# A change to a kernel

A Trainium2 kernel in raw Bass. Each change is traced through the code before it is run; then its result is given, and at the end why.

## The inputs

From the reference program:

~~~python
D_MODEL = 1024
BATCH = 1
SEQ = 256
DEPTH = 2
DEC_BATCH = 8
DEC_SEQ = 8
PAST_LEN = 2048
PAGE_SIZE = 128
N_MEM = 256
D_A = 512
K_A = 31
D_B = 1024
K_B = 4
H_B = 8
BW_B = D_B // H_B
LRU_C = 8.0
D_C = 512
H_C = 4
DH_C = D_C // H_C
N_BRANCH = 3
D_IN = 2 * D_A + 2 * D_B + D_C + N_BRANCH * D_MODEL
SPLITS = (2 * D_A, 2 * D_A + D_B, 2 * D_A + 2 * D_B, 2 * D_A + 2 * D_B + D_C)
D_FF = 2816
N_EXPERTS = 8
TOP_K = 2
D_FF_E = 2816
N_DENSE = (DEPTH + 1) // 2
N_MOE = DEPTH // 2
ALPHA = (2.0 * DEPTH) ** 0.25
BETA = (8.0 * DEPTH) ** -0.25
LN_EPS = 1e-5
kernel_name = 'hybrid_conv_rglru_memxattn_decoder_step'
~~~

The reference program's inputs, by name, type and shape:

~~~text
x_prompt: float32 [1, 256, 1024]
x_sample: float32 [8, 8, 1024]
state_conv_a: float32 [2, 8, 30, 512]
state_conv_b: float32 [2, 8, 3, 1024]
state_rglru: float32 [2, 8, 1024]
cache_mem_k: float32 [2, 8, 256, 4, 128]
cache_mem_v: float32 [2, 8, 256, 4, 128]
mem_prompt: float32 [1, 256, 1024]
w_in: float32 [2, 1024, 6656]
b_in: float32 [2, 6656]
w_conv_a: float32 [2, 31, 512]
b_conv_a: float32 [2, 512]
ln_a_g: float32 [2, 512]
ln_a_b: float32 [2, 512]
w_a_out: float32 [2, 512, 1024]
w_conv_b: float32 [2, 4, 1024]
b_conv_b: float32 [2, 1024]
w_rg_a: float32 [2, 8, 128, 128]
b_rg_a: float32 [2, 1024]
w_rg_x: float32 [2, 8, 128, 128]
b_rg_x: float32 [2, 1024]
lru_lambda: float32 [2, 1024]
w_b_out: float32 [2, 1024, 1024]
w_mem_kv: float32 [2, 1024, 1024]
w_c_out: float32 [2, 512, 1024]
w_mix_out: float32 [2, 1024, 1024]
ln1_g: float32 [2, 1024]
ln1_b: float32 [2, 1024]
w_ff_gate: float32 [1, 1024, 2816]
w_ff_up: float32 [1, 1024, 2816]
w_ff_down: float32 [1, 2816, 1024]
w_router: float32 [1, 1024, 8]
b_router: float32 [1, 8]
w_e_gate: float32 [1, 8, 1024, 2816]
w_e_up: float32 [1, 8, 1024, 2816]
w_e_down: float32 [1, 8, 2816, 1024]
ln2_g: float32 [2, 1024]
ln2_b: float32 [2, 1024]
~~~

## The kernel

This version passes the check below. Parts that the changes do not touch are left out, as marked.

~~~python
from contextlib import ExitStack
import concourse.bass as bass
from concourse import mybir
F32 = mybir.dt.float32
F32R = mybir.dt.float32r
I32 = mybir.dt.int32
U32 = mybir.dt.uint32
ALU = mybir.AluOpType
ACT = mybir.ActivationFunctionType
AX = mybir.AxisListType
P = 128
DEPTH = 2
D = 1024
KT = D // P
SEQ, DEC, DSEQ = 256, 8, 8
NSAMP = DEC * DSEQ
T = SEQ + NSAMP
TOK = [0, 128, T - 128]
DUP = 64
N_MEM = 256
D_A, K_A = 512, 31
D_B, K_B = 1024, 4
D_C, H_C = 512, 4
JA, JB, JC = D_A // P, D_B // P, D_C // P
D_IN = 2 * D_A + 2 * D_B + D_C + 3 * D
D_FF = 2816
FT = D_FF // P
# ... lines 28 to 31 left out
ALPHA = (2.0 * DEPTH) ** 0.25
EPS = 1e-5
QSCALE = float(P) ** -0.5
LN_STEPS = len(TOK)
# ... lines 36 to 38 left out
SPLITS = 3
AHEAD = 2
UNIT = 1024
SBUF_FIRST, SBUF_END = 16512, 229344
# ... lines 43 to 48 stand in the diff
SEG_B = K_B - 1 + DSEQ
LEN_A = K_A - 1 + SEQ + DEC * SEG_A
LEN_B = K_B - 1 + SEQ + DEC * SEG_B
# ... lines 52 to 60 left out
CHUNKS = [[2 * j, 2 * j + 1] for j in range(5)] + [[FT // 2 - 1]]
NJ = len(CHUNKS)
POSITIONS = []
for _j, _pairs in enumerate(CHUNKS):
# ... lines 65 to 67 left out
NPOS = len(POSITIONS)
# ... lines 69 to 71 left out
MID = 3 * len(CHUNKS[0])
# ... lines 73 to 77 left out
XT_TILES = [(BANK_G, 0, 3), (BANK_X, 3, 3), (BANK_U, 6, 2)]
# ... lines 79 to 93 left out
        self.bank, self.use, self.done = bank, use, None
class Plan:
    def __init__(self):
        self.steps = 0
        self.tiles = {}
        self.next_bank = 0
        self.uses = [0] * BANKS
        self.unit_done = []
        self.unit_of = {}
        self.split = {}
    def tile(self, *key, bank=None):
# ... lines 105 to 107 left out
        self.tiles[key] = Tile(bank, self.uses[bank])
        self.uses[bank] += 1
    def step(self, closes=(), unit=None, split=False):
        self.steps += 1
        for key in closes:
            if key not in self.tiles:
                self.tile(*key)
            self.tiles[key].done = self.steps
        if unit is not None:
            self.unit_of[unit] = len(self.unit_done)
            if split:
                self.split[len(self.unit_done)] = len(self.split)
            self.unit_done.append(self.steps)
# ... lines 121 to 131 stand in the diff
def make_plan():
    p = Plan()
    for l in range(DEPTH):
        for n in range(2 * JA):
            p.step([(l, "za", n)], (l, "za", n), split=True)
        p.raw_unit(l, "mem", 0)
        p.raw_unit(l, "mem", 1)
        for n in range(JC):
            p.step([(l, "q", n)], (l, "q", n), split=True)
        for n in range(H_C):
            p.step([(l, "k", n)], (l, "k", n), split=True)
        for m in range(2):
            p.tile(l, "v", m)
        for c in range(4):
            p.step([(l, "v", m) for m in range(2)] if c == 3 else [], (l, "v", c), split=True)
# ... lines 147 to 201 left out
def trunk(nc, x0, x0T, chan, rows, hist, stream, router_w, router_b, experts,
          y, o_a, o_b, o_h, o_k, o_v):
    plan = make_plan()
    n_units = plan.loop_unit
    assert stream.shape[0] == n_units
    with ExitStack() as ctx:
# ... lines 208 to 218 left out
        def sem(name):
            return ctx.enter_context(nc.semaphore(name))
# ... lines 221 to 275 left out
        v, mgh = share(JB * T, ("mgh", KT, T))
# ... lines 277 to 283 left out
        cb = cut(JB * T, JB)
# ... lines 285 to 293 left out
        v, meml, mgl = share(JB * T, ("meml", KT, N_MEM), ("mgl", KT, T))
# ... lines 295 to 310 left out
        hTh, hTl = cut_r("hTh", FT * T, FT), cut_r("hTl", FT * T, FT)
# ... lines 312 to 350 left out
        stats = sb("stats", [P, 3, 2, 6])
        mv = sb("mv", [P, 3, 4])
        lamw = sb("lamw", [P, 6, DEPTH, JB])
# ... lines 354 to 364 left out
        hb_ready, hb_sum = sem("hb_ready"), sem("hb_sum")
        fetch_begun, scatter_begun = sem("fetch_begun"), sem("scatter_begun")
# ... lines 367 to 373 stand in the diff
        sah_ready, sal_ready = sem("sah_ready"), sem("sal_ready")
        hgh_ready, hgl_ready = sem("hgh_ready"), sem("hgl_ready")
        mgh_ready, mgl_ready = sem("mgh_ready"), sem("mgl_ready")
# ... lines 377 to 379 left out
        dhh_ready, dhl_ready = sem("dhh_ready"), sem("dhl_ready")
# ... lines 381 to 391 left out
        eps_ready, bn_done, sa_lin, mg_part = sem("eps_ready"), sem("bn_done"), sem("sa_lin"), sem("mg_part")
# ... lines 393 to 404 left out
        var_ready, std_ready, x_ready = sem("var_ready"), sem("std_ready"), sem("x_ready")
# ... lines 406 to 409 left out
        def tile_of(*key):
            return plan.tiles[key]
        def bank(*key):
            return psum[:, plan.tiles[key].bank, :]
        mem_units = [plan.unit_of[l, "mem", n] for l in range(DEPTH) for n in range(2)]
        def filled(eng, *key):
            eng.wait_ge(mm_done, plan.tiles[key].done)
        def emptied(eng, *key):
            t = plan.tiles[key]
            eng.wait_ge(evac[t.bank], t.use + 1)
        def frees(ins, *key):
            ins.then_inc(evac[plan.tiles[key].bank], 1)
        def take(eng, *key):
            t = plan.tiles[key]
            if t.use:
                eng.wait_ge(evac[t.bank], t.use)
# ... lines 426 to 431 left out
        def parts(eng, *key):
            q = plan.split[plan.unit_of[key]]
            eng.wait_ge(lo_done, q + 1)
            return wh[:, q % SPLITS, :], wl[:, q % SPLITS, :]
        split_steps = [plan.unit_done[u] for u in plan.split]
        def make_hi(act, u):
            q = plan.split[u]
            slot_wait(act, u)
            if q >= SPLITS:
                act.wait_ge(mm_done, split_steps[q - SPLITS])
            act.copy(wh[:, q % SPLITS, :], ring[:, u % SLOTS, :]).then_inc(hi_done, 1)
        def make_lo(dve, u):
            q = plan.split[u]
# ... lines 445 to 450 stand in the diff
        def samp(v):
            return v.rearrange("p (b t) -> p b t", b=DEC)
# ... lines 453 to 459 left out
        def ring_place(m):
            r = RING_ROW[SLOT_OF[m % NPOS]]
            return e_ring[:, (n_units + 2 * r) % SLOTS // 2 if r < SLOTS // 2 else r]
# ... lines 463 to 470 left out
        def expert_lo(dve, m, i=0):
            dve.wait_ge(hi_e, i * NPOS + (m + 1))
            s = SLOT_OF[m % NPOS]
            dve.tensor_tensor(wpl[:, s, :], ring_place(m).rearrange("p u c -> p (u c)"), wph[:, s, :].bitcast(F32),
                              ALU.subtract).then_inc(lo_e, 1)
# ... lines 476 to 487 left out
        def layer_norm_std(act, n):
            act.wait_ge(eps_ready, 1)
            for m, t in enumerate(TURN):
                act.wait_ge(var_ready, 3 * n + m + 1)
                act.activation(mv[:, t, 2:3], mv[:, t, 1:2], ACT.Sqrt, bias=eps_c[:, 0:1])\
                   .then_inc(std_ready, 1)
        block = ctx.enter_context(nc.Block())
        @block.sync
        def _(sp):
            for u in range(n_units):
                if u - SLOTS in plan.split:
                    sp.wait_ge(lo_done, plan.split[u - SLOTS] + 1)
                elif u - SLOTS in mem_units:
                    sp.wait_ge(meml_ready, mem_units.index(u - SLOTS) + 1)
# ... lines 502 to 507 stand in the diff
                  .then_inc(e_full[SLOT_OF[m % NPOS]], 16)
            for m in range(LOAD_AHEAD):
                r = RING_ROW[SLOT_OF[m]]
                if SLOT_OF[m] in SLOT_OF[:m]:
                    sp.wait_ge(lo_e, before_in_slot(m) + 1)
                elif r < SLOTS // 2:
                    for u in (n_units - SLOTS + 2 * r, n_units - SLOTS + 2 * r + 1):
                        sp.wait_ge(lo_done, plan.split[u] + 1)
                else:
                    sp.wait_ge(mm_done, split_steps[-1])
                load(m, 0)
            def expert(i, e, last):
                for m in range(LOAD_AHEAD, last):
                    sp.wait_ge(lo_e, i * NPOS + (before_in_slot(m) + 1))
                    load(m, e + 1 if m >= NPOS else e)
            def free_after(i):
                for m in range(NPOS, NPOS + SPLIT_AHEAD):
                    sp.wait_ge(lo_e, i * NPOS + before_in_slot(m) + 1)
                    sp.sem_inc(e_full[SLOT_OF[m % NPOS]], 16)
# ... lines 527 to 529 left out
            sp.wait_ge(nv_ready, 1)
            nv = sp.value_load(nvi[0:1, 0:1], min_val=NE, max_val=2 * NE)
            with sp.If(nv > NE):
                for m in range(NPOS, NPOS + LOAD_AHEAD):
                    sp.wait_ge(lo_e, (NE - 1) * NPOS + before_in_slot(m) + 1)
                    load(m, 0)
                with sp.Fori(NE, 2 * NE - 1) as i:
# ... lines 537 to 539 left out
            with sp.Else():
                free_after(NE - 1)
            sp.wait_ge(lo_e, nv * NPOS + SPLIT_AHEAD)
            sp.wait_ge(mm_e, nv * NPOS)
            sp.wait_ge(out_moved, nv * 32 + 48)
            for t in TURN:
                for r in range(2):
                    sp.dma_start(outs[:, t, r, :], out_rows[T * r + TOK[t]:T * r + TOK[t] + P])\
# ... lines 548 to 554 stand in the diff
            pool.iota(iota[:], pattern=[[1, CAP]], base=0, channel_multiplier=0,
                      allow_small_or_imprecise_dtypes=True).then_inc(const_ready, 1)
            for t, r0 in enumerate(TOK):
                pool.iota(token[:, t:t + 1], pattern=[[1, 1]], base=r0, channel_multiplier=1,
# ... lines 559 to 564 left out
            for l in range(DEPTH):
                if l:
                    pool.wait_ge(xn_ready, LN_STEPS * 2 * l)
# ... lines 568 to 576 stand in the diff
                    pool.tensor_copy(seg_b(j, 0, K_B - 1), hist_b[:, j]).then_inc(hist_ready, 1)
                pool.memset(ua[:, :, 0:K_A - 1], 0.0).then_inc(hist_ready, 1)
                pool.memset(qpad[:], 0.0).then_inc(hist_ready, 1)
# ... lines 580 to 583 left out
                    pool.wait_ge(x_ready, LN_STEPS * 2 * l)
                pool.dma_start(lnp[:], rows[l, 0:2].partition_broadcast(P)).then_inc(ln_in, 16)
                for n in range(H_C):
# ... lines 587 to 592 stand in the diff
                pool.wait_ge(hist_ready, (l + 1) * HIST)
                for j in range(JA):
                    pool.tensor_copy(tail_a[:, j, 0, :], ua[:, j, SEQ:SEQ + K_A - 1]).then_inc(tails_ready, 1)
# ... lines 596 to 598 left out
                for j in range(JB):
                    emptied(pool, l, "zb", j)
# ... lines 601 to 609 left out
                pool.tensor_copy(tail_h[:, :, 0:1], cb[:, :, SEQ - 1:SEQ]).then_inc(htail_ready, 1)
                pool.tensor_copy(tail_h[:, :, 1:9], cb[:, :, SEQ + DSEQ - 1:T:DSEQ]).then_inc(htail_ready, 1)
                pool.wait_ge(htail_ready, 2 * (l + 1))
                pool.dma_start(o_h[l], tails[:, 216:288]).then_inc(h_out, 16)
                if l == DEPTH - 1:
                    pool.wait_ge(xn_ready, LN_STEPS * (2 * l + 1))
# ... lines 616 to 620 left out
            for t, r in ((0, 0), (1, 0), (2, DUP)):
                pool.dma_start(x_rows[TOK[t] + r:TOK[t] + P], x[r:P, t, :]).then_inc(out_moved, 16)
# ... lines 623 to 646 left out
            pool.dma_start(lnp[:], rows[DEPTH - 1, 2:4].partition_broadcast(P)).then_inc(ln_in, 16)
            for t, r in ((0, 0), (1, 0), (2, DUP)):
                pool.wait_ge(x_ready, LN_STEPS * (2 * DEPTH - 1) + t + 1)
                pool.dma_start(y[TOK[t] + r:TOK[t] + P], x[r:P, t, :]).then_inc(y_out, 16)
            pool.wait_ge(y_out, 48)
            pool.wait_ge(h_out, 16 * DEPTH)
            pool.wait_ge(kv_out, 32 * DEPTH)
            pool.wait_ge(tail_a_out, 16 * DEPTH)
            pool.wait_ge(tail_b_out, 16 * DEPTH)
        @block.scalar
        def _(act):
            def ident_bias(out, in_, bias):
                return act.activation(out, in_, ACT.Identity, bias=bias)
            queue = list(plan.split)
# ... lines 661 to 671 stand in the diff
            def scaled(out, l, name, ln, k):
                return act.activation(out, bank(l, name, k)[:, 0:T], ACT.Identity, scale=col(l, ln + "_g", k),
                                      bias=col(l, ln + "_b", k))
            def made(*key):
                split_for(tile_of(*key).done)
                filled(act, *key)
            for l in range(DEPTH):
                for n in range(JA):
                    if n == 3:
                        for m, u in enumerate(mem_units[2 * l:2 * l + 2]):
# ... lines 682 to 684 left out
                    made(l, "za", 2 * n + 1)
# ... lines 686 to 700 left out
                def exponentials(n):
                    key = (l, "ps", n) if n < 8 else (l, "ss", n - 8)
                    split_for(tile_of(*key).done)
                    act.wait_ge(negmax, 10 * l + SCORES.index(n) + 1)
# ... lines 705 to 778 left out
                split_for(tile_of(l, "ya", 3).done)
# ... lines 780 to 783 left out
                    gates_of(1, n, "ya")
                for n in range(KT):
# ... lines 786 to 792 stand in the diff
                    for k in range(KT):
                        emptied(act, l, "xt", k)
                        act.copy(xTh[:, k], xaff[:, k % 3]).then_inc(xth_ready, 1)
                    for f in range(FT):
                        split_for(tile_of(l, "g", f).done)
                        filled(act, l, "g", f)
                        if f >= 2:
                            emptied(act, l, "g", f - 2)
                        act.activation(dsig[:, f % 2], bank(l, "g", f)[:, 0:T], ACT.Sigmoid).then_inc(dsig_ready, 1)
                        if f:
                            split_for(tile_of(l, "u", f - 1).done)
                            emptied(act, l, "u", f - 1)
                            act.copy(hTh[:, f - 1], dh[:, (f - 1) % 2]).then_inc(dhh_ready, 1)
# ... lines 806 to 812 stand in the diff
                        act.copy(xTh[:, k], xaff[:, k % 3]).then_inc(xth_ready, 1)
                else:
                    for k in range(KT):
                        filled(act, l, "xt", k)
                        frees(scaled(xT[:, k], l, "xt", "ln1", k), l, "xt", k)
            expert_hi(act, 0)
            filled(act, "router")
# ... lines 820 to 823 left out
            def rows_hi(i, n):
                b, k, nk = XT_TILES[n]
                act.wait_ge(xt_done, i * 3 + (n + 1))
                act.copy(xe[:, k:k + nk, HI], psum[:, b, 0:nk * CAP].rearrange("p (k c) -> p k c", k=nk))\
# ... lines 828 to 884 left out
            for m, t in enumerate(TURN):
# ... lines 886 to 888 left out
            layer_norm_std(act, 2 * DEPTH - 1)
        @block.vector
        def _(dve):
            steps = [0]
            def link(ins):
                steps[0] += 1
                ins.then_inc(dve_step, 1)
                dve.wait_ge(dve_step, steps[0])
            def mac(out, in0, scalar, in1):
# ... lines 898 to 915 stand in the diff
                for t in range(4):
                    if t < len(ahead):
                        split_at(*ahead[t])
                    if t < 3:
                        dve.tensor_tensor(v[:, t, :], v[:, t, :], lnp[:, 0, :], ALU.mult).then_inc(xg_ready, 1)
                    if t:
                        dve.wait_ge(xg_ready, 3 * n + t)
                        dve.tensor_tensor(v[:, t - 1, :], v[:, t - 1, :], lnp[:, 1, :], ALU.add)\
                           .then_inc(x_ready, 1)
                dve.wait_ge(x_ready, 3 * (n + 1))
            def turned_lo(l, name, ln, first):
                def low(k):
                    dve.wait_ge(xth_ready, first + k + 1)
                    dve.tensor_tensor(xTl[:, k], xaff[:, k % 3], xTh[:, k].bitcast(F32), ALU.subtract)\
                       .then_inc(xtl_ready, 1)
                for k in range(KT):
                    filled(dve, l, name, k)
                    if k >= 3:
                        dve.wait_ge(xtl_ready, first + k - 2)
                    frees(dve.tensor_scalar(xaff[:, k % 3], bank(l, name, k)[:, 0:T], col(l, ln + "_g", k),
                                            col(l, ln + "_b", k), ALU.mult, ALU.add), l, name, k)
# ... lines 937 to 952 stand in the diff
                   .then_inc(dhl_ready, 1)
            queue = list(plan.split)
            def split_for(step):
                while queue and near(queue[0], step):
# ... lines 957 to 967 stand in the diff
            link(dve.tensor_scalar(lamw[:, 2], lam, -1.0, None, ALU.mult))
            dve.tensor_tensor(lamw[:, 0], lam, lamw[:, 2], ALU.min).then_inc(spl_ask, 1)
            dve.wait_ge(spl_exp, 1)
            link(dve.tensor_scalar(lamw[:, 0], lamw[:, 1], 2.0, None, ALU.add))
            link(dve.reciprocal(lamw[:, 0], lamw[:, 0]))
            link(dve.tensor_tensor(lamw[:, 0], lamw[:, 0], lamw[:, 1], ALU.mult))
            link(dve.tensor_tensor(lamw[:, 3], lamw[:, 0], lamw[:, 0], ALU.mult))
            link(dve.tensor_scalar(lamw[:, 4], lamw[:, 3], 1.0 / 17, 1.0 / 15, ALU.mult, ALU.add))
            for k in (13, 11, 9, 7, 5, 3, 1):
                link(dve.tensor_tensor(lamw[:, 4], lamw[:, 4], lamw[:, 3], ALU.mult))
                link(dve.tensor_scalar(lamw[:, 4], lamw[:, 4], 1.0 / k, None, ALU.add))
            link(dve.tensor_tensor(lamw[:, 4], lamw[:, 4], lamw[:, 0], ALU.mult))
            link(dve.tensor_scalar(lamw[:, 4], lamw[:, 4], 2.0, None, ALU.mult))
            link(dve.tensor_scalar(lamw[:, 2], lamw[:, 2], 0.0, None, ALU.max))
            link(dve.tensor_tensor(lamw[:, 4], lamw[:, 4], lamw[:, 2], ALU.add))
            dve.tensor_scalar(spl[:].rearrange("p (l j) -> p l j", l=DEPTH), lamw[:, 4], -8.0, None, ALU.mult)\
               .then_inc(spl_ready, 1)
            for l in range(DEPTH):
# ... lines 986 to 1002 left out
                for j in range(JA):
                    if j == 3:
                        for n, u in enumerate(mem_units[2 * l:2 * l + 2]):
                            dve.wait_ge(memh_ready, 2 * l + n + 1)
                            dve.tensor_tensor(meml[:, 4 * n:4 * n + 4].rearrange("p a b -> p (a b)"),
                                              ring[:, u % SLOTS, :],
                                              memh[:, 4 * n:4 * n + 4].rearrange("p a b -> p (a b)").bitcast(F32),
                                              ALU.subtract).then_inc(meml_ready, 1)
# ... lines 1011 to 1015 left out
                    dve.scalar_tensor_tensor(out=ua[:, j, K_A - 1:K_A - 1 + SEQ], in0=z[:, 0:SEQ], scalar=b,
                                             in1=sg[:, j, 0:SEQ], op0=ALU.add, op1=ALU.mult).then_inc(glu_done, 1)
# ... lines 1018 to 1084 left out
                for j in range(JA):
                    dve.tensor_scalar(sa[:, j], ca[:, j], col(l, "ln_a_g", j), col(l, "ln_a_b", j),
                                      ALU.mult, ALU.add).then_inc(sa_lin, 1)
# ... lines 1088 to 1103 left out
                def add_gated(br, yk, n, done):
# ... lines 1105 to 1108 left out
                    dve.tensor_tensor(mg[:, n], mg[:, n], part[:, n % 2], ALU.add).then_inc(done, 1)
# ... lines 1110 to 1133 left out
                dve.tensor_tensor_scan(cb.rearrange("p a b -> p (a b)"), aa.rearrange("p a b -> p (a b)"),
                                       ig_flat, 0.0, ALU.mult, ALU.add).then_inc(h_ready, 1)
                dve.wait_ge(h_ready, l + 1)
                split_at(l, "g", 0, 7)
                for n in range(JB):
                    dve.tensor_tensor(gg[:, n], gg[:, n], cb[:, n], ALU.mult).then_inc(hg_ready, 1)
# ... lines 1140 to 1146 left out
                for n in range(KT):
                    split_at(l, "ya", n)
                    add_gated(0, "ya", n, mg_part)
                for n in range(KT):
                    split_at(l, "g", 1, n)
                dve.wait_ge(mg_part, KT * (l + 1))
                def merged_lo(n):
                    dve.wait_ge(mgh_ready, KT * l + n + 1)
                    dve.wait_ge(mg_ready, KT * l + n + 1)
                    dve.tensor_tensor(mgl[:, n], mg[:, n], mgh[:, n].bitcast(F32), ALU.subtract)\
                       .then_inc(mgl_ready, 1)
                for n in range(KT):
                    split_at(l, "yb", n)
                    add_gated(1, "yb", n, mg_ready)
                    if n:
                        merged_lo(n - 1)
# ... lines 1163 to 1173 stand in the diff
                    gain_bias(2 * l, x, [(l, "g", 0), (l, "g", 1), (l, "u", 0)])
                    for f in range(FT):
                        split_at(l, "g", f)
# ... lines 1177 to 1179 left out
                        emptied(dve, l, "g", f)
                        split_at(l, "u", f)
                        filled(dve, l, "u", f)
                        if f >= 2:
                            dve.wait_ge(dhl_ready, f - 1)
                        frees(dve.tensor_tensor(dh[:, f % 2], bank(l, "u", f)[:, 0:T], dlin[:, f % 2], ALU.mult),
                              l, "u", f)
                        emptied(dve, l, "u", f)
# ... lines 1188 to 1196 stand in the diff
                filled(dve, DEPTH - 1, "xt", k)
            gain_bias(2 * DEPTH - 2, x)
# ... lines 1199 to 1207 left out
            filled(dve, "logits")
            for t in range(3):
                ins = dve.tensor_tensor(lg[:, t, :], bank("logits")[:, NE * t:NE * t + NE], brow, ALU.add)
# ... lines 1211 to 1219 left out
            dve.tensor_tensor(gate2[:, :, 0:1], top[:, :, 1:2], top[:, :, 0:1], ALU.subtract).then_inc(top_ready, 1)
# ... lines 1221 to 1249 left out
            dve.tensor_scalar(nvi[:], nmax[:, 1:2], float(NE), None, ALU.add).then_inc(nv_ready, 1)
# ... lines 1251 to 1263 left out
            def rows_chosen(i, chosen):
# ... lines 1265 to 1268 left out
                dve.tensor_scalar(rows_next[0:CAP_B, 1:2], chosen[0:CAP_B, 3:4], float(NO_ROW), None,
                                  ALU.add).then_inc(idx_done, 1)
            def rows_lo(i, n):
                b, k, nk = XT_TILES[n]
# ... lines 1273 to 1276 left out
                dve.tensor_tensor(xe[:, k:k + nk, LO_A], turned[:, :, 0:P], xe[:, k:k + nk, HI_A].bitcast(F32),
                                  ALU.subtract).then_inc(xel_done, 1)
# ... lines 1279 to 1286 left out
            def turn(i, big):
# ... lines 1288 to 1314 left out
                def hidden_lo(j):
# ... lines 1316 to 1321 left out
                    dve.tensor_tensor(hT[:, j // (NJ - 1), 0:nf, LO_A],
                                      psum[:, BANK_T, 0:nf * P].rearrange("p (f c) -> p f c", f=nf),
                                      hT[:, j // (NJ - 1), 0:nf, HI_A].bitcast(F32), ALU.subtract).then_inc(htl_done, 1)
# ... lines 1325 to 1349 left out
                if big:
                    dve.wait_ge(ys_done, i * 2 + 2)
                    for c in range(2):
                        dve.tensor_tensor(ys_b[0:CAP_B, 512 * c:512 * c + 512], psum[0:CAP_B, BANK_DB + c, :],
                                          ys_b[0:CAP_B, 512 * c:512 * c + 512], ALU.add)
# ... lines 1355 to 1358 left out
            for m, t in enumerate(TURN):
                dve.wait_ge(out_scaled, m + 1)
                dve.scalar_tensor_tensor(out=x[:, t, :], in0=x[:, t, :], scalar=ALPHA, in1=outs[:, t, 0, :],
                                         op0=ALU.mult, op1=ALU.add).then_inc(out_first, 1)
                dve.wait_ge(out_first, 2 * m + 1)
# ... lines 1364 to 1370 stand in the diff
            def product(out, lhs, rhs, k, n, **kw):
                return pe.matmul(out, lhs, rhs, start=(k == 0), stop=(k == n - 1), **kw)
            def step(ins):
                ins.then_inc(mm_done, 1)
            def blocks(key, hi, lo, width, kt=KT, unit=None, turned=None):
                h, low = (v.rearrange("p (k n) -> p k n", n=P) for v in (unit or parts(pe, *key)))
                take(pe, *key)
                for k in range(kt):
                    if turned is not None:
                        pe.wait_ge(xtl_ready, turned + k + 1)
                    out = bank(*key)[:, 0:width]
                    pe.matmul(out, h[:, k], hi[:, k], start=(k == 0), stop=False)
# ... lines 1383 to 1402 stand in the diff
                    for k in range(KT):
                        if m == 0:
                            take(pe, l, name, k)
                        ins = pe.transpose(bank(l, name, k)[:, TOK[t]:TOK[t] + P], x[:, t, P * k:P * k + P],
# ... lines 1407 to 1410 left out
            for l in range(DEPTH):
# ... lines 1412 to 1418 left out
                for c in range(4):
                    h, low = parts(pe, l, "v", c)
                    for m in range(2):
                        if c == 0:
                            take(pe, l, "v", m)
                        for k in (2 * c, 2 * c + 1):
                            out, cs = bank(l, "v", m), slice(512 * (k % 2), 512 * (k % 2) + 512)
# ... lines 1426 to 1475 left out
                for br, yk in BRANCHES:
# ... lines 1477 to 1497 left out
                    if br == 2:
                        for h in range(H_C):
                            emptied(pe, l, "o", h)
                    else:
                        pe.wait_ge(sal_ready, JA * (l + 1))
                    hi, lo = (oTh, oTl) if br == 2 else (sah, sal)
                    for n in range(KT):
                        if n % 2 == 0:
                            h, low = parts(pe, l, yk, n // 2)
                        half = slice(512 * (n % 2), 512 * (n % 2) + 512)
                        blocks((l, yk, n), hi, lo, T, kt=4, unit=(h[:, half], low[:, half]))
                    if br == 2:
                        pe.wait_ge(conv_b_done, 4 * (l + 1))
                        for n in range(2 * JB):
                            if n % JB == 0:
                                w = weights(pe, l, "rg", n // JB)
                            take(pe, l, "rg", n)
# ... lines 1515 to 1532 stand in the diff
            for k in range(KT):
                emptied(pe, DEPTH - 1, "xt", k)
                ins = product(bank("router")[0:NE, 0:T], wr[:, k], xT[:, k], k, KT)
            step(ins)
            take(pe, "logits")
            emptied(pe, "router")
            for t, r0 in enumerate(TOK):
                ins = pe.transpose(bank("logits")[:, NE * t:NE * t + NE], lgT[0:NE, r0:r0 + P], ident[0:NE, 0:NE])
            step(ins)
            take(pe, "pos")
# ... lines 1543 to 1556 left out
            def rows_turned(i, n):
                b, k0, nk = XT_TILES[n]
# ... lines 1559 to 1568 left out
            pe.wait_ge(x_ready, LN_STEPS * (2 * DEPTH - 1))
# ... lines 1570 to 1576 left out
            def turn(i, big):
# ... lines 1578 to 1590 left out
                def into(kind, j, b, at, halfway=None):
                    n = len(CHUNKS[j])
                    h, low = split_of(kind, CHUNKS[j][0], n, at)
# ... lines 1594 to 1603 left out
                def into_b(kind, j, b, at):
                    n = len(CHUNKS[j])
                    h, low = split_of(kind, CHUNKS[j][0], n, at)
# ... lines 1607 to 1618 left out
                def down(f, at, hidden):
                    h, low = split_of("down", f, 1, at)
                    for u in range(2):
                        th = hidden[:, 2 * (f % 2) + u]
                        final = f == FT // 2 - 1 and u == 1
                        for c in range(2):
                            cs = slice(512 * c, 512 * c + 512)
# ... lines 1626 to 1650 left out
                with pe.Fori(0, NJ - 2) as j:
                    at, done = i * NPOS + j * MID, i * NJ + j
                    pe.wait_ge(gated_done, done + 1)
                    into("gate", 1, BANK_G, at, lambda: turn_hidden(4, done + 1))
                    if big:
                        pe.wait_ge(idx_done, i + 2)
                        into_b("gate", 1, BANK_X, at)
                        pe.wait_ge(htl_done, done + 1)
# ... lines 1659 to 1661 left out
                    else:
                        pe.wait_ge(htl_done, done + 1)
                    for f in CHUNKS[0]:
                        down(f, at, hT[:, 0])
                last = i * NJ + (NJ - 1)
                pe.wait_ge(gated_done, last)
                into("gate", NJ - 1, BANK_G, begin, lambda: turn_hidden(4, last))
                if big:
                    into_b("gate", NJ - 1, BANK_X, begin)
                    pe.wait_ge(htl_done, last)
# ... lines 1672 to 1674 left out
                else:
                    pe.wait_ge(htl_done, last)
                down(FT // 2 - 3, begin, hT[:, 0])
                pe.wait_ge(gated_done, last + 1)
# ... lines 1679 to 1682 left out
                if big:
                    pe.wait_ge(htl_done, last + 1)
                rows_turned(i + 1, 2)
                if not big:
                    pe.wait_ge(htl_done, last + 1)
# ... lines 1688 to 1719 left out
def kernel(**inputs):
# ... lines 1721 to 1724 left out
    x0 = np.concatenate([a["x_prompt"].reshape(SEQ, D), a["x_sample"].reshape(NSAMP, D)])
# ... lines 1726 to 1748 left out
    cb = r["o_b"].reshape(DEPTH, P, JB, 9, K_B - 1).transpose(0, 3, 4, 2, 1).reshape(DEPTH, 9, K_B - 1, D_B)
    h = r["o_h"].reshape(DEPTH, P, JB, 9).transpose(0, 3, 2, 1).reshape(DEPTH, 9, D_B)
    mk = r["o_k"].transpose(0, 3, 2, 1).reshape(DEPTH, 1, N_MEM, H_C, P)
    mv = r["o_v"].transpose(0, 2, 1, 3).reshape(DEPTH, 1, N_MEM, H_C, P)
# ... lines 1753 to 1755 left out
~~~

## The check

Each version is built for the chip and then run in the instruction-level simulator with its race detector on. The run must end, and the outputs must be finite and agree with the reference within bounds. A version can fail by a data race, a semaphore race, a deadlock, NaN or inf, wrong values, a read of memory that it has not written, or a refusal by the build. The simulator fills memory that was never written with NaN and refuses most reads of bytes that still belong to an earlier tile. The race detector takes semaphore waits and drains, with what follows from them, as order. Queue order serves between TensorE's matmuls and transposes, except in the row-tile case below; on another engine it does not order a compute instruction's write after an earlier compute instruction's read, whatever the distance. It also counts as data races, when nothing orders them, two engines on one PSUM bank and 32-partition quadrant, reads included; two matmuls from different row tiles of one tiling mode into one bank and quadrant; and two Pool instructions in which different Q7 cores both read or both write the same 16 partitions, the cores being counted from each operand's start partition. A wait on an engine's compute instruction covers its earlier compute instructions. Most reads of SBUF or PSUM bytes last written under another tensor's name are refused, padding included.

## Change 1, to the kernel above

~~~diff
--- before.py
+++ after.py
@@ -43,6 +43,7 @@
 BANKS = 8
 TURN = (2, 0, 1)
 MEAN_AFTER = 2
+LAST = 3
 SCORES = [0, 1, 2, 3, 8, 4, 5, 6, 7, 9]
 BRANCHES = [(2, "yc"), (0, "ya"), (1, "yb")]
 SEG_A = K_A - 1 + DSEQ
@@ -121,11 +122,14 @@
     def rows(self, l, name, n_units):
         for n in range(6):
             self.tile(l, name, n)
-        for k in range(n_units - 1):
+        for k in range(n_units - LAST):
             self.step((), (l, name, k), split=True)
         for t in TURN:
-            last = t == TURN[-1]
-            self.step([(l, name, 2 * t), (l, name, 2 * t + 1)], (l, name, n_units - 1) if last else None, split=last)
+            if t == TURN[-1]:
+                for k in range(n_units - LAST, n_units - 1):
+                    self.step((), (l, name, k), split=True)
+            self.step([(l, name, 2 * t), (l, name, 2 * t + 1)],
+                      (l, name, n_units - 1) if t == TURN[-1] else None, split=t == TURN[-1])
     def raw_unit(self, *key):
         self.unit_of[key] = len(self.unit_done)
         self.unit_done.append(self.steps)
@@ -367,7 +371,8 @@
         out_scaled, out_first = sem("out_scaled"), sem("out_first")
         mm_done = sem("mm_done")
         evac = [sem(f"evac{b}") for b in range(BANKS)]
-        x_in, xt_in, par_in = sem("x_in"), sem("xt_in"), sem("par_in")
+        x_in, par_in = sem("x_in"), sem("par_in")
+        xt_in = [sem("xt_in0"), sem("xt_in1")]
         memh_ready, meml_ready = sem("memh_ready"), sem("meml_ready")
         xtl_ready, xn_ready = sem("xtl_ready"), sem("xn_ready")
         oh_ready = sem("oh_ready")
@@ -445,6 +450,8 @@
             dve.wait_ge(hi_done, q + 1)
             dve.tensor_tensor(wl[:, q % SPLITS, :], ring[:, u % SLOTS, :], wh[:, q % SPLITS, :].bitcast(F32),
                                ALU.subtract).then_inc(lo_done, 1)
+        def last_rows(l, name, n_units):
+            return plan.unit_done[plan.unit_of[l, name, n_units - LAST]]
         def near(u, step):
             return (plan.split[u] < sum(done <= step for done in split_steps) + AHEAD and
                     u < sum(done <= step for done in plan.unit_done) + 2 * AHEAD)
@@ -502,6 +509,9 @@
                 elif u >= SLOTS:
                     sp.wait_ge(mm_done, plan.unit_done[u - SLOTS])
                 sp.dma_start(ring[:, u % SLOTS, :], stream[u]).then_inc(slot_full[u % SLOTS], 16)
+                if u == 0:
+                    for k in range(0, KT, 4):
+                        sp.dma_start(cb[:, k:k + 4], x0T[:, k:k + 4]).then_inc(xt_in[k // 4], 16)
             def load(m, e, i=0):
                 first = e * (3 * FT) + unit_at(m % NPOS)
                 sp.dma_start(ring_place(m), experts[bass.ds(first, 2)].rearrange("u p c -> p u c"))\
@@ -548,7 +558,6 @@
                       .then_inc(out_landed[t], 16)
         @block.gpsimd
         def _(pool):
-            pool.dma_start(cb, x0T).then_inc(xt_in, 16)
             pool.dma_start(par[:], chan.rearrange("l p c -> p l c")).then_inc(par_in, 16)
             pool.memset(ones[:], 1.0).then_inc(const_step, 1)
             pool.memset(ident[:], 0.0).then_inc(const_step, 1)
@@ -568,9 +577,6 @@
                 pool.dma_start(small[:], hist[l, :, JA * DEC * (K_A - 1):]).then_inc(hist_small_in, 16)
                 pool.dma_start(gg_flat[:, 0:JA * DEC * (K_A - 1)], hist[l, :, 0:JA * DEC * (K_A - 1)])\
                     .then_inc(hist_in, 16)
-                if l == 0:
-                    for t, r0 in enumerate(TOK):
-                        pool.dma_start(x[:, t, :], x0[r0:r0 + P]).then_inc(x_in, 16)
                 pool.memset(zb[:, :, 0:K_B - 1], 0.0).then_inc(hist_ready, 1)
                 pool.wait_ge(hist_small_in, 16 * (l + 1))
                 for j in range(JB):
@@ -587,6 +593,9 @@
                     emptied(pool, l, "k", n)
                 for n in range(2):
                     emptied(pool, l, "v", n)
+                if l == 0:
+                    for t, r0 in enumerate(TOK):
+                        pool.dma_start(x[:, t, :], x0[r0:r0 + P]).then_inc(x_in, 16)
                 pool.dma_start(o_k[l], kT).then_inc(kv_out, 16)
                 pool.dma_start(o_v[l], vm).then_inc(kv_out, 16)
                 pool.wait_ge(glu_done, 2 * JA * (l + 1))
@@ -661,11 +670,13 @@
             def split_for(step):
                 while queue and near(queue[0], step):
                     make_hi(act, queue.pop(0))
-            for _ in range(SPLITS):
-                make_hi(act, queue.pop(0))
-            act.wait_ge(xt_in, 16)
+            make_hi(act, queue.pop(0))
             for k in range(KT):
+                act.wait_ge(xt_in[k // 4], 16)
                 act.copy(xTh[:, k], cb[:, k]).then_inc(xth_ready, 1)
+                if k == 3:
+                    make_hi(act, queue.pop(0))
+            make_hi(act, queue.pop(0))
             split_for(tile_of(0, "za", 0).done)
             act.wait_ge(spl_ask, 1)
             act.activation(lamw[:, 1], lamw[:, 0], ACT.Exp).then_inc(spl_exp, 1)
@@ -786,7 +797,7 @@
                     split_for(tile_of(l, "yb", n).done)
                     act.wait_ge(mg_ready, KT * l + n + 1)
                     act.copy(mgh[:, n], mg[:, n]).then_inc(mgh_ready, 1)
-                split_for(tile_of(l, "mix", 0).done)
+                split_for(last_rows(l, "mix", KT))
                 layer_norm_std(act, 2 * l)
                 if l % 2 == 0:
                     split_for(tile_of(l, "xt", 0).done)
@@ -806,7 +817,7 @@
                     split_for(tile_of(l, "u", FT - 1).done)
                     emptied(act, l, "u", FT - 1)
                     act.copy(hTh[:, FT - 1], dh[:, (FT - 1) % 2]).then_inc(dhh_ready, 1)
-                    split_for(tile_of(l, "down", 0).done)
+                    split_for(last_rows(l, "down", FT))
                     layer_norm_std(act, 2 * l + 1)
                     for k in range(KT):
                         emptied(act, l, "xt2", k)
@@ -898,18 +909,16 @@
                 return dve.scalar_tensor_tensor(out=out, in0=in0, scalar=scalar, in1=in1, op0=ALU.mult, op1=ALU.add)
             def over(v, n):
                 return v.unsqueeze(1).to_broadcast([P, n, v.shape[-1]])
-            def normalise(n, v):
-                for t in TURN:
-                    for c in range(2):
-                        dve.bn_stats(stats[:, t, c], v[:, t, 512 * c:512 * c + 512]).then_inc(bn_done, 1)
-                for m, t in enumerate(TURN):
-                    dve.wait_ge(bn_done, 6 * n + 2 * m + 2)
-                    dve.bn_aggr(mv[:, t, 0:2], stats[:, t]).then_inc(var_ready, 1)
-                for m, t in enumerate(TURN):
-                    dve.wait_ge(std_ready, 3 * n + m + 1)
-                    link(dve.reciprocal(mv[:, t, 2:3], mv[:, t, 2:3]))
-                    dve.tensor_scalar(v[:, t, :], v[:, t, :], mv[:, t, 0:1], mv[:, t, 2:3],
-                                      ALU.subtract, ALU.mult).then_inc(xn_ready, 1)
+            def spread(n, v, t):
+                for c in range(2):
+                    dve.bn_stats(stats[:, t, c], v[:, t, 512 * c:512 * c + 512]).then_inc(bn_done, 1)
+                dve.wait_ge(bn_done, 6 * n + 2 * TURN.index(t) + 2)
+                dve.bn_aggr(mv[:, t, 0:2], stats[:, t]).then_inc(var_ready, 1)
+            def scaled(n, v, t):
+                dve.wait_ge(std_ready, 3 * n + TURN.index(t) + 1)
+                link(dve.reciprocal(mv[:, t, 2:3], mv[:, t, 2:3]))
+                dve.tensor_scalar(v[:, t, :], v[:, t, :], mv[:, t, 0:1], mv[:, t, 2:3],
+                                  ALU.subtract, ALU.mult).then_inc(xn_ready, 1)
             def gain_bias(n, v, ahead=()):
                 dve.wait_ge(xn_ready, 3 * (n + 1))
                 dve.wait_ge(ln_in, 16 * (n + 1))
@@ -937,16 +946,18 @@
                     if k >= 1:
                         low(k - 1)
                 low(KT - 1)
-            def residual(l, name):
+            def residual(n, l, name):
                 for t in TURN:
                     for c in range(2):
-                        n = 2 * t + c
-                        filled(dve, l, name, n)
+                        m = 2 * t + c
+                        filled(dve, l, name, m)
                         frees(dve.scalar_tensor_tensor(out=x[:, t, 512 * c:512 * c + 512],
                                                        in0=x[:, t, 512 * c:512 * c + 512], scalar=ALPHA,
-                                                       in1=bank(l, name, n), op0=ALU.mult, op1=ALU.add), l, name, n)
-                for n in range(6):
-                    emptied(dve, l, name, n)
+                                                       in1=bank(l, name, m), op0=ALU.mult, op1=ALU.add), l, name, m)
+                    for c in range(2):
+                        emptied(dve, l, name, 2 * t + c)
+                    spread(n, x, t)
+                    scaled(n, x, t)
             def hidden_lo(f):
                 dve.wait_ge(dhh_ready, f + 1)
                 dve.tensor_tensor(hTl[:, f], dh[:, f % 2], hTh[:, f].bitcast(F32), ALU.subtract)\
@@ -957,11 +968,13 @@
                     make_lo(dve, queue.pop(0))
             def split_at(*key):
                 split_for(tile_of(*key).done)
-            for _ in range(SPLITS):
-                make_lo(dve, queue.pop(0))
+            make_lo(dve, queue.pop(0))
             for k in range(KT):
                 dve.wait_ge(xth_ready, k + 1)
                 dve.tensor_tensor(xTl[:, k], cb[:, k], xTh[:, k].bitcast(F32), ALU.subtract).then_inc(xtl_ready, 1)
+                if k == 3:
+                    make_lo(dve, queue.pop(0))
+            make_lo(dve, queue.pop(0))
             dve.memset(eps_c[:], EPS).then_inc(eps_ready, 1)
             dve.wait_ge(par_in, 16)
             lam = par[:, :, COL["lam"]:COL["lam"] + JB]
@@ -1163,11 +1176,10 @@
                 merged_lo(KT - 1)
                 if l == 0:
                     dve.wait_ge(x_in, 16 * len(TOK))
-                split_at(l, "mix", 0)
-                residual(l, "mix")
+                split_for(last_rows(l, "mix", KT))
                 dve.wait_ge(kv_out, 32 * (l + 1))
                 dve.wait_ge(h_out, 16 * (l + 1))
-                normalise(2 * l, x)
+                residual(2 * l, l, "mix")
                 if l % 2 == 0:
                     split_at(l, "xt", 0)
                     turned_lo(l, "xt", "ln1", KT)
@@ -1188,9 +1200,8 @@
                         if f:
                             hidden_lo(f - 1)
                     hidden_lo(FT - 1)
-                    split_at(l, "down", 0)
-                    residual(l, "down")
-                    normalise(2 * l + 1, x)
+                    split_for(last_rows(l, "down", FT))
+                    residual(2 * l + 1, l, "down")
                     turned_lo(l, "xt2", "ln2", 2 * KT)
                     gain_bias(2 * l + 1, x, [(l + 1, "za", n) for n in range(3)])
             for k in range(KT):
@@ -1364,7 +1375,10 @@
                 dve.wait_ge(out_landed[t], 32)
                 mac(x[:, t, :], outs[:, t, 1, :], gates[:, t, 1:2], x[:, t, :]).then_inc(out_first, 1)
             dve.wait_ge(out_first, 6)
-            normalise(2 * DEPTH - 1, x)
+            for t in TURN:
+                spread(2 * DEPTH - 1, x, t)
+            for t in TURN:
+                scaled(2 * DEPTH - 1, x, t)
             gain_bias(2 * DEPTH - 1, x)
         @block.tensor
         def _(pe):
@@ -1383,20 +1397,32 @@
                     pe.matmul(out, h[:, k], lo[:, k], start=False, stop=False)
                     ins = pe.matmul(out, low[:, k], hi[:, k], start=False, stop=(k == kt - 1))
                 step(ins)
-            def rows_of(key, k, nk, hi, lo, tiles=6):
-                h, low = parts(pe, *key)
-                if k == 0:
-                    for n in range(tiles):
-                        take(pe, key[0], key[1], n)
-                for t in TURN:
+            def rows_of(l, name, nk, hi, lo, made):
+                def unit(k, t):
+                    h, low = parts(pe, l, name, k)
                     r0 = TOK[t]
                     for c in range(2):
-                        out, cs = bank(key[0], key[1], 2 * t + c), slice(512 * c, 512 * c + 512)
-                        pe.matmul(out, hi[:, r0:r0 + P], h[:, cs], start=(k == 0), stop=False)
-                        pe.matmul(out, hi[:, r0:r0 + P], low[:, cs], start=False, stop=False)
-                        ins = pe.matmul(out, lo[:, r0:r0 + P], h[:, cs], start=False, stop=(k == nk - 1))
-                    if k == nk - 1 or t == TURN[-1]:
-                        step(ins)
+                        out, cs = bank(l, name, 2 * t + c), slice(512 * c, 512 * c + 512)
+                        pe.matmul(out, hi[:, k, r0:r0 + P], h[:, cs], start=(k == 0), stop=False)
+                        pe.matmul(out, hi[:, k, r0:r0 + P], low[:, cs], start=False, stop=False)
+                        ins = pe.matmul(out, lo[:, k, r0:r0 + P], h[:, cs], start=False, stop=(k == nk - 1))
+                    return ins
+                for k in range(nk - LAST):
+                    made(k)
+                    for t in TURN:
+                        if k == 0:
+                            for c in range(2):
+                                take(pe, l, name, 2 * t + c)
+                        ins = unit(k, t)
+                    step(ins)
+                for t in TURN:
+                    for k in range(nk - LAST, nk):
+                        if t == TURN[0]:
+                            made(k)
+                        ins = unit(k, t)
+                        if t == TURN[-1] and k < nk - 1:
+                            step(ins)
+                    step(ins)
             def turn_x(l, name, n):
                 for m, t in enumerate(TURN):
                     pe.wait_ge(xn_ready, 3 * (n - 1) + m + 1)
@@ -1515,18 +1541,14 @@
                             j = n % JB
                             step(pe.matmul(bank(l, "rg", n)[:, 0:T], w[:, P * j:P * j + P], cb[:, j],
                                            start=True, stop=True))
-                for k in range(KT):
-                    pe.wait_ge(mgl_ready, KT * l + k + 1)
-                    rows_of((l, "mix", k), k, KT, mgh[:, k], mgl[:, k])
+                rows_of(l, "mix", KT, mgh, mgl, lambda k: pe.wait_ge(mgl_ready, KT * l + k + 1))
                 turn_x(l, "xt", 2 * l + 1)
                 if l % 2 == 0:
                     for f in range(0, FT, 2):
                         for w in "gu":
                             for n in (f, f + 1):
                                 blocks((l, w, n), xTh, xTl, T, turned=KT if (w, n) == ("g", 0) else None)
-                    for f in range(FT):
-                        pe.wait_ge(dhl_ready, f + 1)
-                        rows_of((l, "down", f), f, FT, hTh[:, f], hTl[:, f])
+                    rows_of(l, "down", FT, hTh, hTl, lambda f: pe.wait_ge(dhl_ready, f + 1))
                     turn_x(l, "xt2", 2 * l + 2)
             pe.wait_ge(router_in, 32)
             take(pe, "router")
~~~

### Trace

1. Hunks in order.
   - Constant `LAST = 3`.
   - `Plan.rows`: steps and unit closings for "mix" and "down".
   - `xt_in` becomes two semaphores.
   - New `last_rows`.
   - Sync issues two halves of the `cb` load after unit 0. Pool loses its `cb` load.
   - The Pool `x` loads (`x_in`) move behind the "k" and "v" waits.
   - ACT and DVE openings interleave three splits with eight `xTh`/`xTl` pieces.
   - ACT `split_for` before both layer norms uses `last_rows`.
   - `normalise` becomes `spread` and `scaled`; `residual` calls both per t.
   - The `kv_out` and `h_out` waits move before `residual`.
   - The final norm is two loops.
   - PE `rows_of` is rewritten, with two callers.

2. Does the plan's step count match PE's? For "mix" (8 units) the plan takes 5 steps for units 0..4. Then t=2 closes tiles 4,5 and t=0 closes tiles 0,1. For t=1, units 5 and 6 take a step each, and a last step closes tiles 2,3 with unit 7: 10 in all. PE runs k=0..4 with one `step(ins)` each. For t=2 the test `t == TURN[-1]` is false, so there is one step after k=7; t=0 is the same. For t=1 it steps after k=5, after k=6 and after the loop: 10. For "down" (22 units), 19+1+1+3 = 24 on both sides. The old count was n_units-1+3, also 10 and 24.

3. Are the three last units in place together? PE calls `made(k)` and `parts` for k=5,6,7 while t=2, so all must be split before the t=2 step. There are `SPLITS = 3` slots. Let q be unit 5's split number. `last_rows` returns unit 5's done step, so `near` counts q+1 finished splits and admits numbers below q+3: units 5, 6, 7. The stream condition admits four units past unit 5, which also covers unit 7. Unit 7's `make_hi` waits `split_steps[q - SPLITS]` for its own number, which is unit 4's step, reached before the t loop. There is no cycle. DVE makes the same `lo` parts in `split_for(last_rows(...))` before `residual`, so PE does not depend on anything behind `residual`. For "down" the units are 19, 20, 21 and the last wait is on unit 18.

4. Can a slot be overwritten under PE's reads? The unit after "mix" 7 takes unit 5's slot and waits for unit 5's step, which comes after its t=1 matmuls, its last use. Units 0..4 step only after all three t. The ring refill waits on `lo_done` of the split unit, after ACT's copy as well, since DVE waited on `hi_done`.

5. Accumulation. `start=(k == 0)` occurs once per bank, with six tiles in six banks; the closing `stop` is at k=nk-1. Each bank gets k in order 0..7 with the same three products. `take` now precedes each t's first write, for banks 2t and 2t+1. `hi[:, k, r0:r0 + P]` on `mgh` and `hTh` names the columns that `mgh[:, k]` then `[:, r0:r0 + P]` named. `mgl_ready` and `dhl_ready` also imply the high parts, because DVE waited on ACT for those.

6. PSUM: DVE reads tiles 4,5 after their closing step, while PE writes tiles 0..3. Those are other banks. The next user, `turn_x`, takes all its banks at m=0 and waits on `evac`. DVE frees the t=1 banks after PE's last mix step only, needing nothing from `turn_x`.

7. `residual(n, l, name)` in the middle: for t=2, two `scalar_tensor_tensor` instructions write x[:,2]. `emptied` on both tiles waits for their completion before `bn_stats` reads x. `bn_done` goes up by 2; the wait is 6n+2, 6n+4, 6n+6 for TURN index 0, 1, 2. Then `bn_aggr` raises `var_ready` to 3n+1; ACT waits for that and raises `std_ready` to 3n+1; DVE waits for it in `scaled`. `link` orders the reciprocal. The in-place write of x follows the `bn_stats` reads through the `bn_done` wait. That matters because DVE queue order would not order a write after a read; the Trainium skill's Vector engine page likewise says the DRAIN gives no safe read after write.

8. Could ACT be stuck while DVE waits for `std_ready`? ACT reaches `layer_norm_std` after `split_for(last_rows)`. That loop waits on the ring and on PE through unit n-4, which needs `lo` parts and `mgl` or `dhl`; DVE has queued all of these ahead of `residual`. In `layer_norm_std`, the wait for m=1 needs DVE's t=0, whose tile needs only PE. This closes.

9. Reuse of `stats` and `mv` in the next norm: the former norm's `xn_ready` is awaited by `gain_bias`, and ACT's earlier reads precede `std_ready`. ACT's write of `mv[:, t, 2:3]` follows a new `var_ready` issued after that. Norm numbers are 0, 1 for layer 0, 2 for layer 1, 3 last; `layer_norm_std` uses the same. The final norm's wait numbers match too.

10. Does x reach another reader while t=2 is normalised early? PE's earlier transposes are covered by `filled` on "xt" before `gain_bias`, whose `x_ready` wait precedes the next `residual`. `turn_x` waits `3 * (n - 1) + m + 1` on `xn_ready`, still raised in TURN order.

11. `kv_out` and `h_out` waits now precede the freeing of mix banks. Pool's printed path to these DMAs needs "k", "v", "zb", conv and `cb` results, all made before the mix; its `xn_ready` wait stands after the `o_h` DMA. Lines 601-609 are left out and are not guessed at. The removed block carried these same two waits and both survive.

12. `cb` loads: the halves [0:4] and [4:8] each raise their own semaphore to 16, so two DMAs in flight do not share a count. ACT waits `xt_in[k // 4]` before each copy; DVE reads `cb[:, k]` after `xth_ready` k+1, which carries the DMA order. Is an HWDGE queue legal here? The DMA page ties casts to GpSimd, and a float32r destination always casts. `cb` comes from `cut`, not `cut_r`, is read beside `xTh[:, k].bitcast(F32)` without a bitcast, and matches an fp32 source. The helper bodies are left out, but the printed use points to fp32.

13. Opening order: ACT does hi0, copies 0..3, hi1, copies 4..7, hi2. DVE does lo0, low 0..3, lo1, low 4..7, lo2. Each wait names an ACT item already ahead in that order. Sync issues the `cb` halves with no wait, so nothing blocks them.

14. `x` loads: Pool waits for "k" and "v" to be emptied, which happens before the mix. The printed consumer, `dve.wait_ge(x_in, 16 * len(TOK))`, still totals 48 and precedes `residual`. No printed instruction touches x sooner. One more semaphore is used; the full count is partly hidden.

15. Weighing: no fault is established. The riskiest new access is PE's late read of units n-3..n-1 for t=1; `act.wait_ge(mm_done, split_steps[q - SPLITS])` with the moved plan step closes it. The next riskiest, the early in-place norm of x[:,2], is closed by the `emptied`, `bn_done` and `std_ready` waits. The version is expected to pass, with residual risk in the hidden lines.

Verdict before the run: it passes the check (chance of passing: 88 in 100).

### Result

The version passed the check.

## Why change 1 passed

A near version failed with a semaphore race:

~~~text
SemaphoreRace: Activation (I-1762) waits for semaphore $150 xt_in >= 16, which can be met by SP (I-106) (incremented it to 16) and also by SP (I-107) (incremented it to 32): on hardware the wait may pass after either.
~~~

From that version to this one:

~~~diff
--- before.py
+++ after.py
@@ -372,5 +372,6 @@
         mm_done = sem("mm_done")
         evac = [sem(f"evac{b}") for b in range(BANKS)]
-        x_in, xt_in, par_in = sem("x_in"), sem("xt_in"), sem("par_in")
+        x_in, par_in = sem("x_in"), sem("par_in")
+        xt_in = [sem("xt_in0"), sem("xt_in1")]
         memh_ready, meml_ready = sem("memh_ready"), sem("meml_ready")
         xtl_ready, xn_ready = sem("xtl_ready"), sem("xn_ready")
@@ -511,5 +512,5 @@
                 if u == 0:
                     for k in range(0, KT, 4):
-                        sp.dma_start(cb[:, k:k + 4], x0T[:, k:k + 4]).then_inc(xt_in, 16)
+                        sp.dma_start(cb[:, k:k + 4], x0T[:, k:k + 4]).then_inc(xt_in[k // 4], 16)
             def load(m, e, i=0):
                 first = e * (3 * FT) + unit_at(m % NPOS)
@@ -672,5 +673,5 @@
             make_hi(act, queue.pop(0))
             for k in range(KT):
-                act.wait_ge(xt_in, 16 if k < 4 else 32)
+                act.wait_ge(xt_in[k // 4], 16)
                 act.copy(xTh[:, k], cb[:, k]).then_inc(xth_ready, 1)
                 if k == 3:
~~~

The place that could most easily have broken is the split load of `cb`. SP issues `cb[:, k:k + 4]` for k = 0 and k = 4 back to back, with no wait between them. Both can be in flight at once, and ACT starts `act.copy(xTh[:, k], cb[:, k])` on the first half without waiting for the second.

In the near version both raised one `xt_in`, and ACT waited for `16 if k < 4 else 32`. The message says that `xt_in >= 16` can be met by SP I-106 or by I-107. Nothing orders the two completions, so a wait for 16 does not say which half landed. The Trainium skill's DMA page gives the chip side: completion is not FIFO per issuing engine, and two DMAs in flight on one semaphore can fill a count early with increments from both.

`.then_inc(xt_in[k // 4], 16)` and `act.wait_ge(xt_in[k // 4], 16)` give each half its own count. The full 16 on `xt_in[0]` can then come only from the first load. DVE reads `cb[:, k]` behind `xth_ready` k + 1, so it inherits that order.

The deciding rule is in the message, and the DMA page supports it. The moved norm and the new row order also hold: `emptied`, `bn_done` and `std_ready` order each in-place update of x, and the plan and PE agree at 10 and 24 steps.

The trace in hindsight. Step 12 decided it: it saw that the two halves in flight do not share a count; sharing one, with a wait for the first half alone, is the near version's fault. Step 15, though, ranks the split slots and the early norm as riskiest and leaves `xt_in` out.

Step 11 is false in "The removed block carried these same two waits": the `kv_out` and `h_out` waits are unchanged context lines in the diff, and `residual` moved below them. Its "its `xn_ready` wait stands after the `o_h` DMA" names one of two; the other, `LN_STEPS * 2 * l`, opens layer 1 and needs 6, which norms 0 and 1 supply.

Step 12's dtype of `cb` and its source, step 11's lines 601-609 and step 14's semaphore total rested on left-out lines; the pass settles these for the check.

To carry over. When one DMA load is split into pieces that are in flight together and a reader starts on the first piece without waiting for the others, check that this piece shares its completion semaphore with none of the others and that the reader waits for the full 16 on that one.
